# A change to a kernel

A Trainium2 kernel in raw Bass. Each change is traced through the code before it is run; then its result is given, and at the end why.

## The inputs

From the reference program:

~~~python
D_MODEL = 1024
BATCH = 1
SEQ = 2048
DEPTH = 1
DEC_BATCH = 8
DEC_SEQ = 8
PAST_LEN = 4096
PAGE_SIZE = 128
HEAD_DIM = 64
H_A = 4
H_B = 6
H_C = 6
D_A = H_A * HEAD_DIM
D_B = H_B * HEAD_DIM
D_C = H_C * HEAD_DIM
D_MIX = D_A + D_B + D_C
D_FF = 4 * D_MODEL
DILATIONS = ((128, 1), (512, 4), (2048, 16))
MAX_WINDOW = 2048
BLK = 128
MLSTM_CHUNK = 128
RMS_EPS = 1e-6
SB_BIAS_INIT = -8.0
PROJ_SIZES = (D_A, D_A, D_A, D_A, H_A, H_A, D_B, D_B, D_B, D_C, D_C, D_C)
PROJ_COLS = sum(PROJ_SIZES)
kernel_name = 'hymba_mlstm_dilated_stickbreaking_step'
_drawn_inputs = setup_inputs
def setup_inputs(seed: int = 0) -> dict:
    key = jax.random.key(seed)
    ks = jax.random.split(key, 24)
    nrm = jax.random.normal
    n_pages = PAST_LEN // PAGE_SIZE
    n_phys = (DEC_BATCH * n_pages * 5) // 4
    wb = min(MAX_WINDOW, PAST_LEN)
    page_table = jax.random.permutation(ks[9], n_phys)[:DEC_BATCH * n_pages]
    page_table = page_table.reshape(DEC_BATCH, n_pages).astype(jnp.int32)
    return {
        'x_prompt': nrm(ks[0], (BATCH, SEQ, D_MODEL), jnp.float32),
        'x_sample': nrm(ks[1], (DEC_BATCH, DEC_SEQ, D_MODEL), jnp.float32),
        'state_mlstm_c': 0.1 * nrm(ks[2], (DEPTH, DEC_BATCH, H_A, HEAD_DIM, HEAD_DIM), jnp.float32),
        'state_mlstm_n': 0.5 * nrm(ks[3], (DEPTH, DEC_BATCH, H_A, HEAD_DIM), jnp.float32),
        'state_mlstm_m': 0.5 * nrm(ks[4], (DEPTH, DEC_BATCH, H_A), jnp.float32),
        'cache_win_k': nrm(ks[5], (DEPTH, DEC_BATCH, wb, H_B, HEAD_DIM), jnp.float32),
        'cache_win_v': nrm(ks[6], (DEPTH, DEC_BATCH, wb, H_B, HEAD_DIM), jnp.float32),
        'cache_sb_k': nrm(ks[7], (DEPTH, n_phys, PAGE_SIZE, H_C, HEAD_DIM), jnp.float32),
        'cache_sb_v': nrm(ks[8], (DEPTH, n_phys, PAGE_SIZE, H_C, HEAD_DIM), jnp.float32),
        'page_table': page_table,
        'w_in': nrm(ks[10], (DEPTH, D_MODEL, PROJ_COLS), jnp.float32) * D_MODEL ** -0.5,
        'b_igate': 0.1 * nrm(ks[11], (DEPTH, H_A), jnp.float32),
        'b_fgate': 3.0 + 0.1 * nrm(ks[12], (DEPTH, H_A), jnp.float32),
        'b_sb': SB_BIAS_INIT + 0.1 * nrm(ks[21], (DEPTH, H_C), jnp.float32),
        'g_mlstm': 1.0 + 0.05 * nrm(ks[13], (DEPTH, D_A), jnp.float32),
        'w_out': nrm(ks[14], (DEPTH, D_MIX, D_MODEL), jnp.float32) * D_MIX ** -0.5,
        'g_pre_mix': 1.0 + 0.05 * nrm(ks[15], (DEPTH, D_MODEL), jnp.float32),
        'g_post_mix': 1.0 + 0.05 * nrm(ks[16], (DEPTH, D_MODEL), jnp.float32),
        'g_pre_mlp': 1.0 + 0.05 * nrm(ks[17], (DEPTH, D_MODEL), jnp.float32),
        'g_post_mlp': 1.0 + 0.05 * nrm(ks[18], (DEPTH, D_MODEL), jnp.float32),
        'w_up': nrm(ks[19], (DEPTH, D_MODEL, D_FF), jnp.float32) * D_MODEL ** -0.5,
        'w_down': nrm(ks[20], (DEPTH, D_FF, D_MODEL), jnp.float32) * D_FF ** -0.5,
    }
def setup_inputs(seed=0):
    import zlib
    import numpy as np
    out = dict(_drawn_inputs(seed))
    spreads = {}
    factors = {'b_sb': 8.0}
    for name, (base, spread) in spreads.items():
        noise = np.random.default_rng([zlib.crc32(name.encode()), seed]).standard_normal(out[name].shape)
        drawn = base * np.exp(spread * noise) if base else spread * noise
        out[name] = __import__('jax').numpy.asarray(drawn.astype(out[name].dtype))
    for name, factor in factors.items():
        out[name] = (out[name] * factor).astype(out[name].dtype)
    return out
~~~

## The kernel

This version passes the check below. Parts that the changes do not touch are left out, as marked.

~~~python
from contextlib import ExitStack
import concourse.bass as bass
from concourse import mybir
F32 = mybir.dt.float32
F32R = mybir.dt.float32r
I32 = mybir.dt.int32
ALU = mybir.AluOpType
ACT = mybir.ActivationFunctionType
AX = mybir.AxisListType
P = 128
D = 1024
KD = D // P
HD = 64
HA, HB, HC = 4, 6, 6
NA, NB, NC = HA * HD, HB * HD, HC * HD
SEQ = 2048
NT = SEQ // P
DB, DT = 8, 8
NS = DB * DT
# ... lines 20 to 22 left out
WIN = 2048
# ... lines 24 to 30 left out
QB = GF + HA
KB, VB = QB + NB, QB + 2 * NB
QC = QB + 3 * NB
# ... lines 34 to 36 left out
GA, GC, GB = 0, 4, 10
# ... lines 38 to 43 left out
    def sb(self, name, shape, dt=F32):
        return self.ctx.enter_context(self.nc.sbuf_tensor(f"{self.phase}_{name}", shape, dt))
    def ps(self, name, shape):
        return self.ctx.enter_context(self.nc.psum_tensor(f"{self.phase}_{name}", shape, F32))
    def sem(self, name):
        self.sems.append(self.nc.alloc_semaphore(f"{self.phase}_{name}"))
        return self.sems[-1]
# ... lines 51 to 61 left out
def project_phase(nc, A, S, O):
    TILES = NT + 1
    WIDE = 3 * NC
# ... lines 65 to 70 left out
        ident = m.sb("ident", [P, P])
# ... lines 72 to 74 left out
        PT = [m.sb(f"PT{i}", [P, WIDE]) for i in range(2)]
# ... lines 76 to 85 left out
        consts = m.sem("consts")
# ... lines 87 to 321 left out
def stick_prompt_phase(nc, A, S, O):
    CH = 512
    steps = [(g, c, k, max(3 - k, 0) * P) for g in range(3) for c in range(SEQ // CH) for k in range(4 * c + 4)]
    N = len(steps)
    first = [s for s in range(N) if steps[s][2] == 0]
    last = [s for s in range(N) if steps[s][2] == 4 * steps[s][1] + 3]
    LEAD, NB_ = 2, 6
    with ExitStack() as ctx:
# ... lines 330 to 332 left out
        K = [m.sb(f"K{i}", [P, SEQ]) for i in range(2)]
        V = [m.sb(f"V{i}", [P, SEQ // P, P]) for i in range(2)]
# ... lines 335 to 337 left out
        SL = [[m.sb(f"SL{h}{i}", [P, CH]) for i in range(2)] for h in range(2)]
        YS = [m.sb(f"YS{i}", [P, CH]) for i in range(2)]
        ident = m.sb("ident", [P, P])
# ... lines 341 to 346 left out
        YP = [m.ps(f"YP{i}", [P, CH]) for i in range(2)]
        consts = m.sem("consts")
        b_in = m.sem("b_in")
        q_in = [m.sem(f"q_in{i}") for i in range(2)]
        k_in = [m.sem(f"k_in{i}") for i in range(2)]
        v_in = [m.sem(f"v_in{i}") for i in range(2)]
# ... lines 353 to 536 left out
    nat = S["nat"][0:SEQ, QB:QC]
# ... lines 538 to 558 left out
        for trips, first, prev, rows, before in bodies:
# ... lines 560 to 570 left out
        KT = [m.sb(f"KT{i}", [P, 2, 3, P]) for i in range(4)]
        SM = [m.sb(f"SM{i}", [P, HB, 256]) for i in range(2)]
        PR = [m.sb(f"PR{i}", [P, HB, 256]) for i in range(2)]
        PT = [m.sb(f"PT{i}", [P, 3, 4, P]) for i in range(2)]
        OT = [m.sb(f"OT{i}", [P, OUTW]) for i in range(2)]
        nm = [m.sb(f"nm{i}", [P, HB]) for i in range(2)]
        mask = m.sb("mask", [P, 256])
        ident = m.sb("ident", [P, P])
        TP_ = m.ps("TP", [P, 2, 512])
        SP = [m.ps(f"SP{i}", [P, 3, 512]) for i in range(2)]
        consts = m.sem("consts")
# ... lines 582 to 733 left out
def dilated_merge_phase(nc, A, S, O):
    W = NB + 2 * HB
    G0 = NA // P
    with ExitStack() as ctx:
        m = Mem(nc, ctx, "pm")
        R = [m.sb(f"R{i}", [P, 3, W]) for i in range(2)]
# ... lines 740 to 742 left out
        den = [m.sb(f"den{i}", [P, 3, HB]) for i in range(2)]
# ... lines 744 to 746 left out
        ident = m.sb("ident", [P, P])
        YP = m.ps("YP", [P, 3, P])
        consts = m.sem("consts")
# ... lines 750 to 760 left out
        def _(pool):
# ... lines 762 to 765 left out
            pool.affine_select(out=ident[:, :], in_=ident[:, :], compare_op=ALU.not_equal, fill=1.0, base=0,
                               pattern=[[-1, P]], channel_multiplier=1).then_inc(consts, 1)
        @block.sync
        def _(sp):
            def load(t, s):
                sp.dma_start(R[s][:, :, :], S["br"][:, bass.ds(t * P, P), :].rearrange("b p c -> p b c")).then_inc(r_in[s], 16)
# ... lines 772 to 789 left out
        def _(dve):
# ... lines 791 to 793 left out
            with dve.Fori(0, NT // 2) as i:
                for s in range(2):
                    t = i * 2 + s
                    n = [0]
                    def then(ins, base=t * STEPS):
                        n[0] += 1
                        ins.then_inc(dv, 1)
                        dve.wait_ge(dv, base + n[0])
# ... lines 802 to 805 left out
                    dve.tensor_tensor(w[s][:, :, :], mxs, mx[s][:, 1:2, :].broadcast_to([P, 3, HB]), ALU.subtract).then_inc(wa_ok, 1)
# ... lines 807 to 818 left out
                    dve.tensor_copy(YT[s][:, :, :], YP[:, :, :]).then_inc(yc_ok, 1)
# ... lines 820 to 832 left out
def mlstm_chunks(nc, A, S, O, sample):
    R = NS if sample else P
    E1 = HD + 1
    with ExitStack() as ctx:
# ... lines 837 to 843 left out
        ident, tri, ones, last = (m.sb(x, [P, P]) for x in ("ident", "tri", "ones", "last"))
# ... lines 845 to 858 left out
        NU = m.sb("NU", [P, HA, E1])
# ... lines 860 to 886 left out
        ok = {x: m.sem(x + "_ok") for x in names}
# ... lines 888 to 903 left out
        def _(pool):
# ... lines 905 to 911 left out
            then(pool.affine_select(out=ident[:, :], in_=ident[:, :], compare_op=ALU.not_equal, fill=1.0, base=0,
                                    pattern=[[-1, P]], channel_multiplier=1))
# ... lines 914 to 917 left out
            then(pool.affine_select(out=tri[:, :], in_=tri[:, :], compare_op=ALU.is_ge, fill=0.0, base=0,
                                    pattern=[[1, P]], channel_multiplier=-1))
            then(pool.affine_select(out=mask[:, :], in_=mask[:, :], compare_op=ALU.is_ge, fill=NEG, base=0,
                                    pattern=[[-1, P]], channel_multiplier=1))
            if not sample:
                then(pool.affine_select(out=last[:, :], in_=last[:, :], compare_op=ALU.is_ge, fill=0.0, base=-(P - 1),
                                        pattern=[[0, P]], channel_multiplier=1))
            else:
                n = P // DT
                v = lambda x: x[:, :].rearrange("p (b t) -> p b t", t=DT)
                then(pool.affine_select(out=v(tri), in_=v(tri), compare_op=ALU.is_ge, fill=0.0, base=0,
                                        pattern=[[-DT, n], [0, DT]], channel_multiplier=1))
                then(pool.affine_select(out=v(mask), in_=v(mask), compare_op=ALU.is_ge, fill=NEG, base=DT - 1,
                                        pattern=[[DT, n], [0, DT]], channel_multiplier=-1))
                then(pool.affine_select(out=v(last), in_=v(last), compare_op=ALU.is_equal, fill=0.0, base=-(DT - 1),
                                        pattern=[[-DT, n], [0, DT]], channel_multiplier=1))
# ... lines 934 to 936 left out
                then(pool.affine_select(out=blk[:, :], in_=blk[:, :], compare_op=ALU.is_ge, fill=0.0, base=0,
                                        pattern=[[-DT, DB]], channel_multiplier=1))
                then(pool.affine_select(out=blk[:, :], in_=blk[:, :], compare_op=ALU.is_ge, fill=0.0, base=DT - 1,
                                        pattern=[[DT, DB]], channel_multiplier=-1))
                then(pool.affine_select(out=blast[:, :], in_=blast[:, :], compare_op=ALU.is_equal, fill=0.0, base=-(DT - 1),
                                        pattern=[[-DT, DB]], channel_multiplier=1))
                then(pool.affine_select(out=bcol[:, :, :], in_=bcol[:, :, :], compare_op=ALU.is_ge, fill=0.0, base=0,
                                        pattern=[[-DT, DB], [1, NS]], channel_multiplier=0))
                then(pool.affine_select(out=bcol[:, :, :], in_=bcol[:, :, :], compare_op=ALU.is_ge, fill=0.0, base=DT - 1,
                                        pattern=[[DT, DB], [-1, NS]], channel_multiplier=0))
            pool.sem_inc(ok["ready"], 1)
        @block.sync
        def _(sp):
# ... lines 950 to 953 left out
            if sample:
                sp.dma_start(C0[0:HD, :, :, :], A["state_c"].rearrange("b h e d -> e b h d")).then_inc(ok["w_in"], 16)
                sp.dma_start(C0[HD:E1, :, :, :], A["state_n"].rearrange("(a b) h d -> a b h d", a=1)).then_inc(ok["w_in"], 16)
                for q in range(DB):
                    sp.dma_start(mr[q * DT:(q + 1) * DT, :], A["state_m"][q:q + 1, :].broadcast_to([DT, HA])).then_inc(ok["w_in"], 16)
            def load(t, s):
                cols = bass.ds(t * P + row0, R)
                sp.dma_start(X[s][0:R, :], S["nat"][cols, 0:QB]).then_inc(x_in[s], 16)
                sp.dma_start(QT[s][:, :, :], S["qkT"][0:2, :, cols].rearrange("g p t -> p g t")).then_inc(x_in[s], 16)
                for h in range(2):
                    half = slice(h * HD, (h + 1) * HD)
                    sp.dma_start(KZ[s][half, h, :, :], S["qkT"][2:4, half, cols].rearrange("g p t -> p g t")).then_inc(x_in[s], 16)
# ... lines 966 to 1015 left out
        def _(dve):
# ... lines 1017 to 1037 left out
            def chunk(t, s):
# ... lines 1039 to 1074 left out
                if sample:
                    for b in range(DB):
                        dve.tensor_scalar(VM[:, b, :, :], VX[r, :, :], blk[r, b:b + 1], None, ALU.mult)
                        ins = dve.tensor_scalar(DS[:, b, :], EE[r, 0, :], blast[r, b:b + 1], None, ALU.mult)
                    ins.then_inc(ok["vm"], 1)
                run("num", tt(NU[r, :, :], pQ[r, :, :], bc(EX[r, 0, :], E1), ALU.mult), "inter", "wex")
                run("num2", tt(NU[r, :, :], NU[r, :, :], pI[r, :, :], ALU.add), "intra", "num")
                den = NU[r, :, HD:E1].rearrange("p h a -> p (h a)")
                run("den", lambda: dve.scalar_tensor_tensor(out=dn[r, :], in0=den, scalar=-1.0, in1=den, op0=ALU.mult, op1=ALU.max), "num2")
                run("den2", tt(dn[r, :], dn[r, :], EX[r, 1, :], ALU.max), "den")
                run("rden", lambda: dve.reciprocal(dn[r, :], dn[r, :]), "den2")
                run("h", tt(HH[r, :, :], NU[r, :, 0:HD], bc(dn[r, :], HD), ALU.mult), "rden")
                run("hsq", tt(HS[r, :, :], HH[r, :, :], HH[r, :, :], ALU.mult), "h")
                run("ssq", lambda: dve.reduce_sum(r1[r, :], HS[r, :, :], AX.X), "hsq")
                run("y1", tt(OG[r, :], OG[r, :], gm[r, :], ALU.mult), "og2")
                run("y2", tt(YY[r, :, :], HH[r, :, :], OG[r, :].rearrange("p (h e) -> p h e", e=HD), ALU.mult), "y1")
                run("y3", tt(YY[r, :, :], YY[r, :, :], bc(rs[r, :], HD), ALU.mult), "rsq", "y2")
                if not sample:
                    dve.wait_ge(ok["up"], n)
                    for h in range(HA):
                        half = slice(h % 2 * HD, (h % 2 + 1) * HD)
                        dve.scalar_tensor_tensor(out=CT[half, 0, h, :], in0=CT[half, 0, h, :], scalar=EE[half, 0, h:h + 1],
                                                 in1=pU[half, h, 0:E1], op0=ALU.mult, op1=ALU.add)
# ... lines 1098 to 1101 left out
            if sample:
                dve.wait_ge(x_in[0], 64)
                for g in range(2):
                    ins = dve.tensor_tensor(QM[:, g, :, :], QT[0][:, g, None, :].broadcast_to([P, DB, NS]), bcol[:, :, :], ALU.mult)
                ins.then_inc(ok["blkm"], 1)
            chunks(dve, chunk)
            if sample:
                dve.wait_ge(ok["vm"], 1)
                dve.wait_ge(ok["up"], 1)
                for half in range(4):
# ... lines 1112 to 1114 left out
                    for b in range(2):
                        ins = dve.tensor_tensor(C1[:, 2 * half + b, :, :], C0[:, 2 * half + b, :, :],
                                                dec[:, b, :, None].broadcast_to([E1, HA, HD]), ALU.mult)
# ... lines 1118 to 1128 left out
        def _(pe):
# ... lines 1130 to 1141 left out
            def chunk(t, s):
# ... lines 1143 to 1161 left out
                pe.matmul(pB[r, 16:16 + 2 * HA], last[r, 0:R], GM[r, :], start=True, stop=True).then_inc(ok["lastr"], 1)
# ... lines 1163 to 1185 left out
                    if half > 1:
                        pe.wait_ge(ok["num"], half)
                    for j in range(2):
                        for h in range(HA):
                            b = 2 * half + j
                            ins = pe.matmul(pC[0:E1, half % 2, (j * HA + h) * HD:(j * HA + h + 1) * HD], VM[:, b, h, :], KW[0:NS, h, :],
                                            start=True, stop=True)
                    ins.then_inc(ok["tail"], 1)
            else:
                pe.wait_ge(ok["done"], NT + 2)
                for h in range(HA):
                    ins = pe.transpose(pU[0:E1, h, :], CT[:, 0, h, :], ident[:, :])
                ins.then_inc(ok["tail"], 1)
def mlstm_phase(nc, A, S, O):
    mlstm_chunks(nc, A, S, O, False)
    mlstm_chunks(nc, A, S, O, True)
def window_masks():
    import math
    lg = [NEG, 0.0, math.log(2.0), math.log(3.0)]
    def count(d):
        return sum(0 <= d <= w and d % dil == 0 for w, dil in ((128, 1), (512, 4), (2048, 16)))
    cached = [256 * j + 16 * (p // 8) + p % 8 if j < 6 else 1536 + 128 * (j - 6) + p for j in range(10) for p in range(P)]
    row = [[lg[count(WIN + t - pos)] for pos in cached] + [lg[count(t - new)] for new in range(DT)] for t in range(DT)]
    rest = [0.0] * len(row[0])
    return ((row + row) + [rest] * (2 * DT)) * 3
def dilated_sample_phase(nc, A, S, O):
    PAIRS, HT_, TL, HW = 3, 2 * DT, 10, 32
    R, KEYS = PAIRS * HW, TL * P
    COLS_ = KEYS + DT
# ... lines 1215 to 1224 stand in the diff
        VN = m.sb("VN", [DT, DB, NB])
        QD = m.sb("QD", [P, DB, PAIRS, HW])
        MW = m.sb("MW", [R, COLS_])
        Z = [m.sb(f"Z{i}", [R, COLS_]) for i in range(2)]
        PT = [m.sb(f"PT{i}", [P, TL + 1, R]) for i in range(2)]
# ... lines 1230 to 1285 stand in the diff
                if b + 1 < DB:
                    keys(b + 1)
                act.wait_ge(ok["nm"], b + 1)
                act.activation(Z[s][:, :], Z[s][:, :], ACT.Exp, bias=nm[s][:, :], accum_out=den[s][:, :]).then_inc(ok["e"], 1)
                act.wait_ge(ok["pt"], 3 * b + 2)
                act.activation(PT[s][:, 4:8, :], PTP[1][:, 0:4 * R].rearrange("p (r c) -> p r c", c=R), ACT.Copy).then_inc(ok["ptc_a"], 1)
            act.wait_ge(ok["y"], 1)
            for c in range(2):
                act.dma_start(S["yT"][2:5, :, SEQ + c * NS:SEQ + (c + 1) * NS].rearrange("g p t -> p g t"), YA[:, :, :]).then_inc(y_out, 16)
            act.wait_ge(y_out, 32)
        @block.vector
        def _(dve):
            dve.memset(QD[:, :, :, :], 0.0).then_inc(ok["qdz"], 1)
            dve.wait_ge(ok["qdz"], 1)
            dve.wait_ge(ok["new_in"], 64)
            for h in range(2):
                half = slice(h * HD, (h + 1) * HD)
                ins = dve.tensor_scalar(QD[half, :, :, h * DT:(h + 1) * DT].rearrange("p b g t -> p g b t"),
# ... lines 1304 to 1320 stand in the diff
                dve.wait_ge(ok["z"], b + 1)
                if b >= 2:
                    dve.wait_ge(ok["pt"], 3 * (b - 1))
                dve.tensor_tensor_reduce(out=Z[s][:, :], in0=ZP[0:R, 0:COLS_], in1=MW[:, :], scale=1.0, scalar=-3e38,
                                         op0=ALU.add, op1=ALU.max, accum_out=mx[s][:, :]).then_inc(ok["zm"], 1)
                dve.wait_ge(ok["zm"], b + 1)
                dve.tensor_scalar(nm[s][:, :], mx[s][:, :], -1.0, None, ALU.mult).then_inc(ok["nm"], 1)
                if b + 1 < DB:
# ... lines 1329 to 1342 stand in the diff
                half = slice(h * HD, (h + 1) * HD)
                ins = dve.tensor_copy(YA[half, :, :].rearrange("p g (b t) -> p g b t", t=DT), fin[half, :, :, h * DT:(h + 1) * DT])
# ... lines 1345 to 1366 stand in the diff
                    for g in range(PAIRS):
                        pe.matmul(ZP[g * HW:(g + 1) * HW, a * P:(a + n) * P], QD[:, b, g, :], KT[b % 2][:, g, a * P:(a + n) * P], start=True, stop=True)
                for g in range(PAIRS):
                    ins = pe.matmul(ZP[g * HW:(g + 1) * HW, KEYS:COLS_], QD[:, b, g, :], KN[:, g, b * DT:(b + 1) * DT], start=True, stop=True)
                ins.then_inc(ok["z"], 1)
            def weights(b):
                s = b % 2
                pe.wait_ge(ok["e"], b + 1)
                for i, (a, n) in enumerate(TB):
                    if i == 0 and b:
# ... lines 1377 to 1412 stand in the diff
    NG, C = PAGES // NP, PAIRS * HT_
    N, HW = DB * NG, 32
    BANKS = 3
    FROM_ACT = (0, 2, 4)
    with ExitStack() as ctx:
        m = Mem(nc, ctx, "sc")
        table = m.sb("table", [1, DB * PAGES], I32)
        KP = [m.sb(f"KP{i}", [P, NP, NC]) for i in range(NG)]
        VP = [m.sb(f"VP{i}", [P, NP, NC]) for i in range(NG)]
        KT = [m.sb(f"KT{i}", [P, PAIRS, NP * P]) for i in range(2)]
        QL = m.sb("QL", [P, PAIRS, NS])
        KN = m.sb("KN", [P, PAIRS, NS])
        VN = m.sb("VN", [NS, NC])
        QD = m.sb("QD", [P, DB, PAIRS, HW])
        bsb = m.sb("bsb", [P, HC])
        BB = m.sb("BB", [P, NP, C])
        ZS = [m.sb(f"ZS{i}", [PAIRS * HW, 4 * P]) for i in range(2)]
        ZB = [m.sb(f"ZB{i}", [P, NP, C]) for i in range(2)]
        E = m.sb("E", [P, NP, C])
        L = [m.sb(f"L{i}", [P, NP, C]) for i in range(2)]
        SL = [m.sb(f"SL{i}", [P, NP + 1, C]) for i in range(2)]
        AR = m.sb("AR", [P, NP, C])
        T = [m.sb(f"T{i}", [P, NP, PAIRS, HW]) for i in range(2)]
        SI = m.sb("SI", [P, DB, C])
        YS = m.sb("YS", [P, DB, NC])
        YN = m.sb("YN", [P, DB, PAIRS, HT_])
        YA = m.sb("YA", [P, PAIRS, NS])
        maskn = m.sb("maskn", [NS, DB, HT_])
        ident = m.sb("ident", [P, P])
        fold = m.sb("fold", [P, HW])
        ntri = m.sb("ntri", [P, P])
        nones = m.sb("nones", [P, P])
        KTP = [m.ps(f"KTP{i}", [P, 4, P]) for i in range(BANKS)]
# ... lines 1446 to 1448 left out
        YP = m.ps("YP", [P, NC])
        consts = m.sem("consts")
# ... lines 1451 to 1453 left out
        new_in = m.sem("new_in")
        k_in = [m.sem(f"k_in{i}") for i in range(NG)]
        v_in = [m.sem(f"v_in{i}") for i in range(NG)]
# ... lines 1457 to 1460 left out
        kt_ps = m.sem("kt_ps")
        kt_a = m.sem("kt_a")
        kt_v = m.sem("kt_v")
# ... lines 1464 to 1481 left out
        qs, ks = S["qkT"][GC:GC + 3, :, SEQ:SEQ + NS], S["qkT"][GC + 3:GC + 6, :, SEQ:SEQ + NS]
        def copied(eng, u):
            a = sum((6 * (u // 6) + j) <= u for j in FROM_ACT) + len(FROM_ACT) * (u // 6)
            if u % 6 in FROM_ACT:
                eng.wait_ge(kt_a, a)
            else:
                eng.wait_ge(kt_v, u + 1 - a)
# ... lines 1489 to 1492 left out
        def load(eng, dst, src, landed, pages, q):
            for r in range(NP):
                eng.dma_start(dst[q][:, r, :], src[bass.ds(pages[NP - 1 - r], 1), :, :].rearrange("a p c -> p (a c)")).then_inc(landed[q], 16)
        @block.gpsimd
        def _(pool):
            pool.memset(ident[:, :], 0.0)
            pool.memset(fold[:, :], 0.0)
# ... lines 1500 to 1504 left out
            pool.affine_select(out=ident[:, :], in_=ident[:, :], compare_op=ALU.not_equal, fill=1.0, base=0,
                               pattern=[[-1, P]], channel_multiplier=1).then_inc(consts, 1)
            pool.affine_select(out=ntri[:, :], in_=ntri[:, :], compare_op=ALU.is_ge, fill=0.0, base=0,
                               pattern=[[-1, P]], channel_multiplier=1).then_inc(consts, 1)
            pool.wait_ge(consts, 3)
            new = maskn[:, :, :].rearrange("p b (h t) -> p b h t", h=2)
            pool.affine_select(out=new, in_=new, compare_op=ALU.is_ge, fill=NEG, base=0,
                               pattern=[[-DT, DB], [0, 2], [0, DT]], channel_multiplier=1).then_inc(consts, 1)
            pool.wait_ge(consts, 4)
            pool.affine_select(out=new, in_=new, compare_op=ALU.is_gt, fill=NEG, base=0,
                               pattern=[[DT, DB], [0, 2], [1, DT]], channel_multiplier=-1).then_inc(consts, 1)
            for c in range(P // HW):
                pool.wait_ge(consts, 5 + c)
                pool.affine_select(out=fold[:, :], in_=fold[:, :], compare_op=ALU.not_equal, fill=1.0, base=-c * HW,
                                   pattern=[[-1, HW]], channel_multiplier=1).then_inc(consts, 1)
            pool.wait_ge(t_in, 16)
            for q in range(NG):
                load(pool, VP, A["cache_sb_v"], v_in, pages_of(mybir.EngineType.Pool, 0, q), q)
            with pool.Fori(1, DB) as b:
                for q in range(NG):
                    pages = pages_of(mybir.EngineType.Pool, b, q)
                    wait_apart(pool, av_ok, b * NG + (q - NG + 1), passed_pool)
                    load(pool, VP, A["cache_sb_v"], v_in, pages, q)
        @block.sync
        def _(sp):
            sp.dma_start(table[:, :], A["page_table"].rearrange("(a b) j -> a (b j)", a=1)).then_inc(t_in, 16)
            sp.dma_start(QL[:, :, :], qs.rearrange("g p t -> p g t")).then_inc(new_in, 16)
            sp.dma_start(KN[:, :, :], ks.rearrange("g p t -> p g t")).then_inc(new_in, 16)
            sp.dma_start(VN[:, :], O["s_sv"]).then_inc(new_in, 16)
            sp.dma_start(bsb[:, :], row_bcast(A["b_sb"], P)).then_inc(new_in, 16)
            sp.wait_ge(t_in, 16)
            for q in range(NG):
                load(sp, KP, A["cache_sb_k"], k_in, pages_of(mybir.EngineType.SP, 0, q), q)
            with sp.Fori(1, DB) as b:
                for q in range(NG):
                    pages = pages_of(mybir.EngineType.SP, b, q)
                    wait_apart(sp, kt_ps, (b * NG + (q - NG)) * 6 + 6, passed)
                    load(sp, KP, A["cache_sb_k"], k_in, pages, q)
        @block.scalar
        def _(act):
# ... lines 1545 to 1551 left out
            act.activation(T[0][0:NS, :, :, 0:HT_], AR[0:NS, :, :].rearrange("p b (g c) -> p b g c", g=PAIRS), ACT.Exp).then_inc(setup_e, 1)
            def keys(n, j):
                act.wait_ge(kt_ps, n * 6 + j + 1)
                half, g = divmod(j, PAIRS)
                act.activation(KT[n % 2][:, g, half * 4 * P:(half + 1) * 4 * P], KTP[j % BANKS][:, :, :].rearrange("p r k -> p (r k)"),
                               ACT.Copy).then_inc(kt_a, 1)
            def logits(n, half):
# ... lines 1559 to 1561 left out
                act.activation(ZS[half][:, :], ZT[0:PAIRS * HW, :], ACT.Copy).then_inc(zs_ok, 1)
            def weights(n):
                act.wait_ge(ar_ok, n + 1)
                act.activation(T[n % 2][:, :, :, 0:HT_], AR[:, :, :].rearrange("p r (g c) -> p r g c", g=PAIRS), ACT.Exp).then_inc(a_ok, 1)
# ... lines 1566 to 1583 left out
            for half in range(2):
                act.wait_ge(yc_ok, 1)
                act.dma_start(S["yT"][5:8, :, SEQ + half * NS:SEQ + (half + 1) * NS].rearrange("g p t -> p g t"), YA[:, :, :]).then_inc(y_out, 16)
            act.wait_ge(y_out, 32)
        @block.vector
        def _(dve):
            dve.wait_ge(new_in, 64)
# ... lines 1591 to 1623 left out
            def keys(n, j):
                dve.wait_ge(kt_ps, n * 6 + j + 1)
                half, g = divmod(j, PAIRS)
                dve.tensor_copy(KT[n % 2][:, g, half * 4 * P:(half + 1) * 4 * P],
                                KTP[j % BANKS][:, :, :].rearrange("p r k -> p (r k)")).then_inc(kt_v, 1)
# ... lines 1629 to 1639 left out
            def output(b):
                dve.wait_ge(av_ok, (b + 1) * NG)
                dve.tensor_copy(YS[:, b, :], YP[:, :]).then_inc(ys_ok, 1)
# ... lines 1643 to 1645 left out
            for n in range(N):
# ... lines 1647 to 1655 left out
                src = SI[:, b, :] if q == 0 else SL[1 - s][:, NP, :]
                dve.tensor_copy(SL[s][:, 0, :], src).then_inc(s_ok, 1)
# ... lines 1658 to 1673 left out
            fin = KTP[0][:, :, :].rearrange("p r k -> p (r k)")[:, 0:PAIRS * DB * HT_].rearrange("p (g b c) -> p g b c", g=PAIRS, b=DB)
# ... lines 1675 to 1680 left out
        def _(pe):
# ... lines 1682 to 1694 left out
            def turn(n, banks):
                for j in banks:
                    u = 6 * n + j
                    if j == 0:
                        pe.wait_ge(k_in[n % NG], (n // NG + 1) * 16 * NP)
                    if u >= BANKS:
                        copied(pe, u - BANKS)
                    half, g = divmod(j, PAIRS)
                    for i in range(4):
                        ins = pe.transpose(KTP[j % BANKS][:, i, :], KP[n % NG][:, 4 * half + i, g * P:(g + 1) * P], ident[:, :])
                    ins.then_inc(kt_ps, 1)
# ... lines 1706 to 1728 left out
            def values(n):
                s, (b, q) = n % 2, divmod(n, NG)
                pe.wait_ge(v_in[q], (b + 1) * 16 * NP)
# ... lines 1732 to 1734 left out
                for quad in range(0, NP, 4):
                    for g in range(PAIRS):
                        for c in range(4):
                            ins = pe.matmul(YP[c * HW:(c + 1) * HW, g * P:(g + 1) * P], T[s][:, quad + c, g, :], VP[q][:, quad + c, g * P:(g + 1) * P],
                                            start=(q == 0 and quad == 0 and g == 0), stop=(q == NG - 1 and quad == NP - 4),
                                            skip_group_check=True)
# ... lines 1741 to 1760 left out
            fin = KTP[0][:, :, :].rearrange("p r k -> p (r k)")[:, 0:PAIRS * DB * HT_].rearrange("p (g b c) -> p g b c", g=PAIRS, b=DB)
# ... lines 1762 to 1765 left out
def mix_out_phase(nc, A, S, O):
    with ExitStack() as ctx:
# ... lines 1768 to 1774 left out
        ident = m.sb("ident", [P, P])
# ... lines 1776 to 1779 left out
        V = m.sb("V", [P, D])
# ... lines 1781 to 1791 left out
        consts = m.sem("consts")
# ... lines 1793 to 1808 left out
        TILES = NT + 1
        @block.sync
        def _(sp):
# ... lines 1812 to 1815 left out
            def load(t):
                s, cols = t % 2, slice(t * P, t * P + P)
                if t >= 2:
                    sp.wait_ge(yl_ok, t - 1)
                sp.dma_start(Y[s][:, :, :], S["yT"][:, :, cols].rearrange("g p t -> p g t")).then_inc(y_in[s], 16)
# ... lines 1821 to 1851 left out
        def _(pool):
# ... lines 1853 to 1855 left out
            pool.affine_select(out=ident[:, :], in_=ident[:, :], compare_op=ALU.not_equal, fill=1.0, base=0,
                               pattern=[[-1, P]], channel_multiplier=1).then_inc(consts, 1)
# ... lines 1858 to 1866 left out
        def _(act):
            act.wait_ge(consts, 3)
            for k in range(KD):
                act.wait_ge(w_in[k % 4], 16 * (k // 4 + 1))
                act.activation(WH[:, k, :], W[k % 4][:, :], ACT.Copy).then_inc(wh_ok, 1)
# ... lines 1872 to 1882 left out
        def _(dve):
# ... lines 1884 to 1893 left out
            for t in range(TILES):
                s = t % 2
                dve.wait_ge(root_ok, 2 * t + 1)
                dve.reciprocal(st[s][:, 2:3], st[s][:, 1:2]).then_inc(rec_ok, 1)
                dve.wait_ge(rec_ok, 2 * t + 1)
                dve.scalar_tensor_tensor(out=V[:, :], in0=Z[s][:, :, :].rearrange("p a b -> p (a b)"), scalar=st[s][:, 2:3],
                                         in1=g_post[:, :], op0=ALU.mult, op1=ALU.mult).then_inc(v_ok, 1)
# ... lines 1901 to 1904 left out
                dve.tensor_tensor(X1[s][:, :], V[:, :], X[s][:, :], ALU.add).then_inc(x1_ok, 1)
# ... lines 1906 to 1908 left out
                dve.reciprocal(st[s][:, 5:6], st[s][:, 4:5]).then_inc(rec_ok, 1)
                dve.wait_ge(rec_ok, 2 * t + 2)
                dve.tensor_scalar(XN[s][:, :], X1[s][:, :], st[s][:, 5:6], None, ALU.mult).then_inc(xn_ok, 1)
# ... lines 1912 to 1935 left out
            def turn(t):
                s = t % 2
                pe.wait_ge(xn_ok, t + 1)
                if t:
                    pe.wait_ge(h_ok, t)
                for k in range(KD):
                    ins = pe.transpose(HP[:, k // 4, (k % 4) * P:(k % 4 + 1) * P], XN[s][:, k * P:(k + 1) * P], ident[:, :])
                ins.then_inc(turned, 1)
# ... lines 1944 to 1948 left out
def mlp_phase(nc, A, S, O):
    CH = 424
    TOKENS = SEQ + NS
    NCH = -(-TOKENS // CH)
    N = [min(CH, TOKENS - c * CH) for c in range(NCH)]
# ... lines 1954 to 1967 left out
    with ExitStack() as ctx:
# ... lines 1969 to 1971 left out
        ident = m.sb("ident", [P, P])
# ... lines 1973 to 1983 left out
        R = [m.sb(f"R{i}", [P, CH]) for i in range(RT)]
# ... lines 1985 to 1988 left out
        consts = m.sem("consts")
# ... lines 1990 to 2288 left out
            def turn(c, q):
                off, rows, _ = tiles(c)[q]
                t = c * TQ + q
                pe.wait_ge(za_ok, c * 4 + 4)
                pe.wait_ge(zv_ok, c * 4 + 4)
                if c < NCH - 1 and q >= 2:
                    pe.wait_ge(zn_ok, t - 1)
                out = turned_tile(c, q)
                for k in range(KD):
                    ins = pe.transpose(out[0:rows, k // 4, (k % 4) * P:(k % 4 + 1) * P], HZ[:, k, off:off + rows], ident[:, :])
                ins.then_inc(turned, 1)
# ... lines 2300 to 2309 left out
def build(nc, A, O):
    S = {name: nc.dram_tensor(f"scratch_{name}", shape, F32).ap() for name, shape in (
# ... lines 2312 to 2352 left out
    arrays, A, O = {}, {}, {}
# ... lines 2354 to 2363 left out
~~~

## The check

Each version is built for the chip and then run in the instruction-level simulator with its race detector on. The run must end, and the outputs must be finite and agree with the reference within bounds. A version can fail by a data race, a semaphore race, a deadlock, NaN or inf, wrong values, a read of memory that it has not written, or a refusal by the build. The simulator fills memory that was never written with NaN and refuses most reads of bytes that still belong to an earlier tile.

## Change 1, to the kernel above

~~~diff
--- before.py
+++ after.py
@@ -1215,10 +1215,11 @@
     SPANS = ((0, 4), (4, 4), (8, 2))
     NBANK = PAIRS * len(SPANS)
     TB = ((0, 4), (4, 4), (8, 3))
+    NK, FA, FV = 3, (NBANK + 1) // 2, NBANK // 2
     with ExitStack() as ctx:
         m = Mem(nc, ctx, "sd")
-        K = [m.sb(f"K{i}", [P, TL, NB]) for i in range(2)]
-        V = [m.sb(f"V{i}", [P, TL, NB]) for i in range(2)]
+        K = [m.sb(f"K{i}", [P, TL, NB]) for i in range(NK)]
+        V = [m.sb(f"V{i}", [P, TL, NB]) for i in range(NK)]
         KT = [m.sb(f"KT{i}", [P, PAIRS, KEYS]) for i in range(2)]
         QL = m.sb("QL", [P, PAIRS, NS])
         KN = m.sb("KN", [P, PAIRS, NS])
@@ -1230,56 +1231,62 @@
         mx = [m.sb(f"mx{i}", [R, 1]) for i in range(2)]
         nm = [m.sb(f"nm{i}", [R, 1]) for i in range(2)]
         den = [m.sb(f"den{i}", [R, 1]) for i in range(2)]
-        rd = [m.sb(f"rd{i}", [R, 1]) for i in range(2)]
-        YS = m.sb("YS", [R, DB, NB])
+        rd = [m.sb(f"rd{i}", [HW, PAIRS]) for i in range(2)]
+        YS = [m.sb(f"YS{i}", [P, NB]) for i in range(2)]
+        YN = m.sb("YN", [HW, DB, PAIRS, P])
         YA = m.sb("YA", [P, PAIRS, NS])
         ident = m.sb("ident", [P, P])
+        fold = m.sb("fold", [P, HW])
         KTP = [m.ps(f"KTP{i}", [P, 4 * P]) for i in range(2)]
         ZP = m.ps("ZP", [P, 3 * 4 * P])
         PTP = [m.ps(f"PTP{i}", [P, 4 * P]) for i in range(2)]
         YP = m.ps("YP", [P, NB])
-        names = ["consts", "new_in", "qd", "qdz", "kt_ps", "kt_a", "kt_v", "z", "zm", "nm", "e", "pt", "ptc_a", "ptc_v", "rd", "av", "ys", "fin", "y"]
+        names = ["consts", "new_in", "qd", "qdz", "kt_ps", "kt_a", "kt_v", "z", "zm", "nm", "e", "pt", "ptc_a", "ptc_v", "rd", "av", "ys", "fold", "yn", "fin", "y"]
         ok = {x: m.sem(x + "_ok") for x in names}
         passed = m.sem("passed")
-        k_in = [m.sem(f"k_in{i}") for i in range(2)]
-        v_in = [m.sem(f"v_in{i}") for i in range(2)]
+        k_in = [m.sem(f"k_in{i}") for i in range(NK)]
+        v_in = [m.sem(f"v_in{i}") for i in range(NK)]
         y_out = m.sem("y_out")
         block = ctx.enter_context(nc.Block())
+        def load(eng, b, dst, src, landed):
+            seq = src[b, :, :]
+            far = seq[0:1536, :].rearrange("(j n r) c -> j n r c", j=6, r=16)
+            for j in range(6):
+                eng.dma_start(dst[b % NK][:, j, :], far[j, :, 0:8, :]).then_inc(landed[b % NK], 16)
+            eng.dma_start(dst[b % NK][:, 6:TL, :], seq[1536:WIN, :].rearrange("(j p) c -> p j c", p=P)).then_inc(landed[b % NK], 16)
         @block.gpsimd
         def _(pool):
-            pool.memset(ident[:, :], 0.0).then_inc(ok["consts"], 1)
+            pool.memset(ident[:, :], 0.0)
+            pool.memset(fold[:, :], 0.0).then_inc(ok["consts"], 1)
             pool.wait_ge(ok["consts"], 1)
             pool.affine_select(out=ident[:, :], in_=ident[:, :], compare_op=ALU.not_equal, fill=1.0, base=0,
                                pattern=[[-1, P]], channel_multiplier=1).then_inc(ok["consts"], 1)
+            for c in range(P // HW):
+                pool.wait_ge(ok["consts"], 2 + c)
+                pool.affine_select(out=fold[:, :], in_=fold[:, :], compare_op=ALU.not_equal, fill=1.0, base=-c * HW,
+                                   pattern=[[-1, HW]], channel_multiplier=1).then_inc(ok["consts"], 1)
+            for b in range(DB):
+                if b >= NK:
+                    pool.wait_ge(ok["av"], b - NK + 1)
+                load(pool, b, V, A["cache_win_v"], v_in)
         @block.sync
         def _(sp):
-            for g, x in ((GB, QL), (GB + 3, KN)):
-                sp.dma_start(x[:, :, :], S["qkT"][g:g + 3, :, SEQ:SEQ + NS].rearrange("g p t -> p g t")).then_inc(ok["new_in"], 16)
-            sp.dma_start(VN[:, :, :], S["nat"][SEQ:SEQ + NS, VB:QC].rearrange("(b t) c -> t b c", t=DT)).then_inc(ok["new_in"], 16)
-            sp.dma_start(MW[:, :], A["window_mask"]).then_inc(ok["new_in"], 16)
-            def load(b, dst, src, landed):
-                seq = src[b, :, :]
-                far = seq[0:1536, :].rearrange("(j n r) c -> j n r c", j=6, r=16)
-                for j in range(6):
-                    sp.dma_start(dst[b % 2][:, j, :], far[j, :, 0:8, :]).then_inc(landed[b % 2], 16)
-                sp.dma_start(dst[b % 2][:, 6:TL, :], seq[1536:WIN, :].rearrange("(j p) c -> p j c", p=P)).then_inc(landed[b % 2], 16)
             for b in range(DB):
-                if b >= 2:
-                    sp.wait_ge(ok["kt_ps"], (b - 1) * NBANK)
-                load(b, K, A["cache_win_k"], k_in)
-                if b >= 2:
-                    sp.wait_ge(ok["av"], b - 1)
-                load(b, V, A["cache_win_v"], v_in)
+                if b >= NK:
+                    sp.wait_ge(ok["kt_ps"], (b - NK + 1) * NBANK)
+                load(sp, b, K, A["cache_win_k"], k_in)
         @block.scalar
         def _(act):
+            for g, x in ((GB, QL), (GB + 3, KN)):
+                act.dma_start(x[:, :, :], S["qkT"][g:g + 3, :, SEQ:SEQ + NS].rearrange("g p t -> p g t")).then_inc(ok["new_in"], 16)
+            act.dma_start(MW[:, :], A["window_mask"]).then_inc(ok["new_in"], 16)
+            act.dma_start(VN[:, :, :], S["nat"][SEQ:SEQ + NS, VB:QC].rearrange("(b t) c -> t b c", t=DT)).then_inc(ok["new_in"], 16)
             act.preload_act_table_set("natural_log_exp_and_others")
             def keys(b):
-                for i in range(NBANK):
-                    u = b * NBANK + i
-                    if u % 2 == 0:
-                        g, (a, n) = i // 3, SPANS[i % 3]
-                        act.wait_ge(ok["kt_ps"], u + 1)
-                        act.activation(KT[b % 2][:, g, a * P:(a + n) * P], KTP[0][:, 0:n * P], ACT.Copy).then_inc(ok["kt_a"], 1)
+                for i in range(0, NBANK, 2):
+                    g, (a, n) = i // 3, SPANS[i % 3]
+                    act.wait_ge(ok["kt_ps"], b * NBANK + i + 1)
+                    act.activation(KT[b % 2][:, g, a * P:(a + n) * P], KTP[0][:, 0:n * P], ACT.Copy).then_inc(ok["kt_a"], 1)
             keys(0)
             for b in range(DB):
                 s = b % 2
@@ -1304,17 +1311,20 @@
                                         QL[half, :, :].rearrange("p g (b t) -> p g b t", t=DT), SCALE, None, ALU.mult)
             ins.then_inc(ok["qd"], 1)
             def keys(b):
-                for i in range(NBANK):
-                    u = b * NBANK + i
-                    if u % 2 == 1:
-                        g, (a, n) = i // 3, SPANS[i % 3]
-                        dve.wait_ge(ok["kt_ps"], u + 1)
-                        dve.tensor_copy(KT[b % 2][:, g, a * P:(a + n) * P], KTP[1][:, 0:n * P]).then_inc(ok["kt_v"], 1)
+                for i in range(1, NBANK, 2):
+                    g, (a, n) = i // 3, SPANS[i % 3]
+                    dve.wait_ge(ok["kt_ps"], b * NBANK + i + 1)
+                    dve.tensor_copy(KT[b % 2][:, g, a * P:(a + n) * P], KTP[1][:, 0:n * P]).then_inc(ok["kt_v"], 1)
             def output(b):
-                s = b % 2
                 dve.wait_ge(ok["av"], b + 1)
+                if b >= 2:
+                    dve.wait_ge(ok["fold"], b - 1)
+                dve.tensor_copy(YS[b % 2][:, :], YP[:, :]).then_inc(ok["ys"], 1)
+            def divide(b):
+                dve.wait_ge(ok["fold"], b + 1)
                 dve.wait_ge(ok["rd"], b + 1)
-                dve.tensor_scalar(YS[:, b, :], YP[0:R, :], rd[s][:, :], None, ALU.mult).then_inc(ok["ys"], 1)
+                dve.tensor_tensor(YN[:, b, :, :], KTP[1][0:HW, 0:NB].rearrange("p (g c) -> p g c", g=PAIRS),
+                                  rd[b % 2][:, :, None].broadcast_to([HW, PAIRS, P]), ALU.mult).then_inc(ok["yn"], 1)
             keys(0)
             for b in range(DB):
                 s = b % 2
@@ -1329,14 +1339,16 @@
                     keys(b + 1)
                 if b:
                     output(b - 1)
-                dve.wait_ge(ok["e"], b + 1)
-                dve.reciprocal(rd[s][:, :], den[s][:, :]).then_inc(ok["rd"], 1)
                 dve.wait_ge(ok["pt"], 3 * b + 1)
                 dve.tensor_copy(PT[s][:, 0:4, :], PTP[0][:, 0:4 * R].rearrange("p (r c) -> p r c", c=R)).then_inc(ok["ptc_v"], 1)
                 dve.wait_ge(ok["pt"], 3 * b + 3)
                 dve.tensor_copy(PT[s][0:DT, 10, :], PTP[0][0:DT, 2 * R:3 * R])
                 dve.tensor_copy(PT[s][:, 8:10, :], PTP[0][:, 0:2 * R].rearrange("p (r c) -> p r c", c=R)).then_inc(ok["ptc_v"], 1)
+                if b:
+                    divide(b - 1)
+                dve.reciprocal(rd[s][:, :], PTP[1][0:HW, 4 * R:4 * R + PAIRS]).then_inc(ok["rd"], 1)
             output(DB - 1)
+            divide(DB - 1)
             dve.wait_ge(ok["fin"], 1)
             fin = PTP[1][:, 0:PAIRS * DB * HT_].rearrange("p (g b c) -> p g b c", g=PAIRS, b=DB)
             for h in range(2):
@@ -1345,22 +1357,21 @@
             ins.then_inc(ok["y"], 1)
         @block.tensor
         def _(pe):
-            pe.wait_ge(ok["consts"], 2)
-            def turn(b, some):
-                for i in some:
-                    u = b * NBANK + i
-                    if i == 0:
-                        pe.wait_ge(k_in[b % 2], (b // 2 + 1) * 112)
-                    if u >= 2:
-                        pe.wait_ge(ok["kt_a" if u % 2 == 0 else "kt_v"], u // 2)
+            pe.wait_ge(ok["consts"], 6)
+            def turn(b):
+                pe.wait_ge(k_in[b % NK], (b // NK + 1) * 112)
+                for i in range(NBANK):
+                    if i >= 2 or b:
+                        pe.wait_ge(ok["kt_v" if i % 2 else "kt_a"], b * (FV if i % 2 else FA) + i // 2)
+                    if i == 1 and b >= 3:
+                        pe.wait_ge(ok["yn"], b - 2)
                     g, (a, n) = i // 3, SPANS[i % 3]
                     for j in range(n):
-                        ins = pe.transpose(KTP[u % 2][:, j * P:(j + 1) * P], K[b % 2][:, a + j, g * P:(g + 1) * P], ident[:, :])
+                        ins = pe.transpose(KTP[i % 2][:, j * P:(j + 1) * P], K[b % NK][:, a + j, g * P:(g + 1) * P], ident[:, :])
                     ins.then_inc(ok["kt_ps"], 1)
             def logits(b):
-                last = (b + 1) * NBANK
-                pe.wait_ge(ok["kt_a"], (last + 1) // 2)
-                pe.wait_ge(ok["kt_v"], last // 2)
+                pe.wait_ge(ok["kt_a"], (b + 1) * FA)
+                pe.wait_ge(ok["kt_v"], (b + 1) * FV)
                 if b:
                     pe.wait_ge(ok["zm"], b)
                 for a, n in SPANS:
@@ -1377,36 +1388,55 @@
                         pe.wait_ge(ok["ptc_v"], 2 * b)
                     if i == 1 and b:
                         pe.wait_ge(ok["ptc_a"], b)
+                        pe.wait_ge(ok["rd"], b)
                     if i == 2:
                         pe.wait_ge(ok["ptc_v"], 2 * b + 1)
                     for j in range(n):
                         c = slice((a + j) * P, min((a + j + 1) * P, COLS_))
                         w = c.stop - c.start
                         ins = pe.transpose(PTP[i % 2][0:w, j * R:(j + 1) * R], Z[s][:, c], ident[0:R, 0:R])
+                    if i == 1:
+                        for g in range(PAIRS):
+                            ins = pe.matmul(PTP[1][0:HW, 4 * R + g:4 * R + g + 1], ident[0:R, g * HW:(g + 1) * HW], den[s][:, :], start=True, stop=True)
                     ins.then_inc(ok["pt"], 1)
             def values(b):
                 s = b % 2
-                pe.wait_ge(v_in[s], (b // 2 + 1) * 112)
+                pe.wait_ge(v_in[b % NK], (b // NK + 1) * 112)
                 pe.wait_ge(ok["ptc_v"], 2 * b + 2)
                 pe.wait_ge(ok["ptc_a"], b + 1)
                 if b:
                     pe.wait_ge(ok["ys"], b)
-                for j in range(TL):
-                    pe.matmul(YP[0:R, :], PT[s][:, j, :], V[s][:, j, :], start=(j == 0), stop=False)
-                pe.matmul(YP[0:R, :], PT[s][0:DT, TL, :], VN[:, b, :], start=False, stop=True).then_inc(ok["av"], 1)
+                for quad in range(0, TL + 1, 4):
+                    for g in range(PAIRS):
+                        for j in range(quad, min(quad + 4, TL + 1)):
+                            n = P if j < TL else DT
+                            v = V[b % NK][:, j, g * P:(g + 1) * P] if j < TL else VN[:, b, g * P:(g + 1) * P]
+                            c = j % 4
+                            ins = pe.matmul(YP[c * HW:(c + 1) * HW, g * P:(g + 1) * P], PT[s][0:n, j, g * HW:(g + 1) * HW], v,
+                                            start=(quad == 0 and g == 0), stop=(j + 4 > TL), skip_group_check=True)
+                ins.then_inc(ok["av"], 1)
+            def folded(b):
+                pe.wait_ge(ok["ys"], b + 1)
+                pe.wait_ge(ok["kt_v"], min(b + 3, DB) * FV)
+                if b:
+                    pe.wait_ge(ok["yn"], b)
+                pe.matmul(KTP[1][0:HW, 0:NB], fold[:, :], YS[b % 2][:, :], start=True, stop=True).then_inc(ok["fold"], 1)
             pe.wait_ge(ok["qd"], 1)
-            turn(0, range(NBANK))
+            turn(0)
             for b in range(DB):
                 logits(b)
                 if b + 1 < DB:
-                    turn(b + 1, range(NBANK))
+                    turn(b + 1)
                 weights(b)
+                if b:
+                    folded(b - 1)
                 values(b)
-            pe.wait_ge(ok["ys"], DB)
+            folded(DB - 1)
+            pe.wait_ge(ok["yn"], DB)
             fin = PTP[1][:, 0:PAIRS * DB * HT_].rearrange("p (g b c) -> p g b c", g=PAIRS, b=DB)
             for g in range(PAIRS):
                 for b in range(DB):
-                    ins = pe.matmul(fin[:, g, b, :], YS[:, b, g * P:(g + 1) * P], ident[0:R, g * HW:g * HW + HT_], start=True, stop=True)
+                    ins = pe.matmul(fin[:, g, b, :], YN[0:HT_, b, g, :], ident[0:HT_, 0:HT_], start=True, stop=True)
             ins.then_inc(ok["fin"], 1)
 def stick_sample_phase(nc, A, S, O):
     NP, PAIRS, HT_ = 8, 3, 2 * DT
~~~

### Trace

1. The hunks, in order.
- Constants: NK=3, and with NBANK=9, FA=5 and FV=4. K and V go to three slots.
- rd becomes [32,3], YS two [128,384] slots, YN [32,8,3,128] and fold [128,32] are new. Semaphores fold and yn are new; k_in and v_in have three each.
- Pool builds fold and loads V; sync loads only K; the scalar queue loads QL, KN, MW, VN.
- ACT and DVE `keys` split by `i` parity instead of `u`.
- DVE: `output` copies YP to YS; `divide` writes YN from KTP[1]; rd is the reciprocal of PTP[1] columns 384..386.
- PE: `turn`, `logits`, `weights` (den matmuls), `values` (four 32-column tiles), `folded` into KTP[1], and `fin` from YN.

2. Space. K and V: 6×15360 = 92160 B. KT 30720, QL and KN 1536, VN 12288, QD 3072, MW and Z 15456, PT 8448, YS 3072, YN 12288, the rest about 1.5 KB. The sum is about 180.5 KB, under the roughly 208 KiB usable. PSUM stays at 2+3+2+1 = 8 banks.

3. Setup. The fold memset increments consts to 1, the ident select to 2, and the four fold selects wait 2, 3, 4, 5 and end at 6. `pe.wait_ge(ok["consts"], 6)` matches. The ident memset has no increment. It precedes the fold memset whose completion is awaited, and every core works on its own 16 partitions in both, so each core finishes ident before fold. The fold value is 1 where p = 32c+h, over all c. new_in receives four increments of 16, and DVE waits 64 before it writes the scaled QL into QD; PE waits qd, so KN and VN are covered.

4. Slots of three. K at b=3 waits kt_ps 9, the end of turn(0); b=7 waits 45, the end of turn(4), the previous user of slot 1. V at b=3 waits av 1. Seven DMAs give 112 per load, and `(b // NK + 1) * 112` gives 112 for b=0..2, 224 for 3..5, 336 for 6 and 7. A later load of a slot starts only after its earlier wait was met, so no increments mix.

5. KTP banks. ACT takes i=0,2,4,6,8 from KTP[0], DVE 1,3,5,7 from KTP[1]. At b=1, i=0 waits kt_a 5; i=1 waits kt_v 4; i=3 waits 5. Each is the preceding read of that bank. `logits` waits 5(b+1) and 4(b+1), all copies.
KTP[1] is also written by `folded`. folded(b-1) in trip b waits kt_v min(b+2,8)*4, the reads of turn(b+1): trip 1 waits 12, which keys(0..2) supply before output(0); trip 7 waits 32. It waits yn b-1 for the earlier divide. Does turn overwrite a fold still being read? turn(3) in trip 2 follows folded(0), and `if i == 1 and b >= 3` waits yn 1, divide(0). turn(7) waits yn 5, divide(4), while the last fold issued by trip 5 is folded(4). It closes; turn(1) and turn(2) precede any fold.

6. Deadlock. Trip 1: PE runs logits(1), turn(2), weights(1), folded(0), values(1). DVE runs zm, nm, keys(2), output(0), the PTP[0] copies, divide(0), reciprocal(1). weights(1) at i=1 waits rd 1, done at the end of DVE's trip 0; i=2 waits ptc_v 3, DVE's first copy, placed before divide(0). folded(0) waits ys 1, from output(0), which needs av 1 from values(0). divide(0) needs fold 1, which does not wait on divide(0). values(1) waits ptc_v 4, also before divide. In trip 3, output(2) waits fold 1, from PE's trip 1. At the end output(7) needs fold 6 and av 8; folded(7) needs ys 8 and yn 7; divide(7) needs fold 8. No cycle.

7. YS and rd reuse. YS[0] is rewritten by output(2) after fold 1, the reader of batch 0. rd[0] is rewritten at b=2; divide(0) finished before, because turn(3) waited yn 1 ahead of weights(2). divide waits rd, so its same-engine read sees landed data.

8. The den matmuls. `ident[0:R, g*HW:(g+1)*HW]` is [96,32] and den is [96,1], so column g is den[32g+m], matching [HW,PAIRS]. Columns 384..386 fit the 512-column bank. Each has start and stop set; the Trainium skill's PSUM page says start clears bits over the bank and quadrant but leaves the data, so the transposes at columns 0..383 survive. The increment sits on the last of the three. `e` covers den's write; den[s] is rewritten two trips later, behind zm, z and PE order.

9. Values. YP quadrants c=0..3 take j=c, c+4, c+8. Only quad 0, g=0 has start; g=1 and g=2 find cleared bits in that quadrant and overwrite. Quad 4 and 8 add. c=3 ends at j=7, and `j + 4 > TL` is true from 7 on. All 128 rows are written before the YS copy. The unused rows of each 32 come from zero QD columns with mask 0, so they are finite. VN and PT at j=10 use 8 partitions each. Pairs align: PT columns 32g with V columns 128g.

10. Folding, division and the end. fold.T @ YS gives [32,384]; YN multiplies by rd, one value per row and g, broadcast over the 128 columns. One input is PSUM and one SBUF, which is legal. fin is YN[0:16].T with a 16×16 identity, [128,16], into PTP[1], after yn 8; that follows rd 8, and values(7) followed ptc_a 8, so both readers are done.

11. PTP[1] now has two readers. ACT copies columns 0..383 after pt 3b+2; DVE reads 384..386 after pt 3b+3, with no wait on ptc_a. The next write waits both ptc_a and rd, so no write races a read. Two reads alter no bytes, yet the skill's PSUM page counts ACT and DVE reads in one bank × quadrant at once as a collision, and no semaphore orders them. Can they overlap in time? pt 3b+3 needs ptc_v 2b+1 and three more transposes after the den matmuls, then DVE makes two PSUM copies (and from b=1 divide, behind folded) before the reciprocal. ACT's one 384-column copy starts at 3b+2, with its queue waiting there, and by the skill's cycle table takes about (172+384)/1.2 = 463 ns. DVE's copies alone take about (120+96 + 120+192)/0.96 = 550 ns. Overlap is unlikely in a run; a checker that flags unordered reads would still object.

12. Weighing. Counts, shapes, slots and waits agree, and no cycle appears. The riskiest new access is the fold in KTP[1], closed by `pe.wait_ge(ok["yn"], b - 2)` and the kt_v wait in `folded`. The residual risk is the unordered ACT and DVE read of the PTP[1] bank, a B if it counts. A pass is expected.

Verdict before the run: it passes the check (chance of passing: 76 in 100).

### Result

The version failed with a data race.

~~~text
PsumBankConflict: PSUM bank conflict (core 0): DVE READ(sd_PTP1) and the earlier Activation READ(sd_PTP1) both use PSUM bank 6, partitions 0-31, and nothing orders them: the earlier instruction is Activation instruction #1626 and engine DVE is only synchronized with Activation instructions through #1625.
Prior Instruction I-16237 : ACT Activation wait:S[sd_pt_ok]>=2 out=[dt.float32@sd_PT0_set+384:[[1056, 128], [1, 384]]] in=[dt.float32@sd_PTP1_set:[[512, 128], [1, 384]], 0, 1, 0] func=ActivationFunctionType.Copy  update:S[sd_ptc_a_ok]++1
Current Instruction I-16362 : DVE Reciprocal out=[dt.float32@sd_rd0_set:[[3, 32], [1, 3]]] in=[dt.float32@sd_PTP1_set+384:[[512, 32], [1, 3]]]  update:S[sd_rd_ok]++1
~~~

## Trying a fix

Step 11 of the trace found this pair. The message shows it in batch 0: ACT's copy of `PTP[1]`, #1626, waits `pt` 2, while DVE's reciprocal is synchronized only through #1625. The reciprocal must wait for that batch's `ptc_a`; the other printed banks shared between engines have their waits.

~~~diff
--- before.py
+++ after.py
@@ -1347,4 +1347,5 @@
                 if b:
                     divide(b - 1)
+                dve.wait_ge(ok["ptc_a"], b + 1)
                 dve.reciprocal(rd[s][:, :], PTP[1][0:HW, 4 * R:4 * R + PAIRS]).then_inc(ok["rd"], 1)
             output(DB - 1)
~~~

ACT increments `ptc_a` once per batch, on completion of its copy, so `b + 1` orders the two reads. That copy needs `pt` 3b+2 and earlier ACT work, none of which waits for this reciprocal's `rd`, so no cycle arises. The next write of `PTP[1]` already waits for both `ptc_a` and `rd`. The remaining risk is a later fault that the first one hid, such as in the folding or the four-quadrant accumulation; the recount found none. Chance of passing: 88 in 100.

The patched version passed the check.

The run confirms that `dve.wait_ge(ok["ptc_a"], b + 1)` closes the reported race, and the check finds no second fault behind it; the patched version was not run on a chip. The patch cures the fault. It gives up the chance for DVE's reciprocal to overlap ACT's copy of the same batch, and nothing else of the change. The printed lines show no other place to mend.

## Why change 1 failed

The deciding rule comes from the message and the Trainium skill's PSUM page: two engines on one bank and quadrant need an order, even for two reads of disjoint columns.

Before the change the reciprocal read `den` in SBUF, after waiting `e`. Inside the loop over batches only ACT read `PTP[1]`; DVE read it only at the end, through `fin`.

On a chip an overlap would raise `PSUM_COLLISION` and could give wrong data; whether the two reads overlap there is not run.

The trace in hindsight. Step 11 found the exact pair: "with no wait on ptc_a", and "no semaphore orders them". It then asked whether the reads overlap in time and set 463 ns for ACT against 550 ns for DVE. The arithmetic is right. The difference of 87 ns leaves out the time from `pt` 3b+2 to `pt` 3b+3, which adds to the margin, but no margin from a cycle table is an order. The skill's ScalarE page, with 186 ns + 0.833·N, gives about 506 ns for the same 384 columns and shrinks that difference to about 44 ns. Trip 0 has no `divide`, so the margin is thinnest there.

Step 11 even said that a checker which flags unordered reads "would still object". The check as stated includes a race detector, and a data race fails it. Step 12's claim that the waits agree is false for this pair, which has none, and so is the expectation of a pass. It called the fault residual and named the fold in `KTP[1]` as the riskiest access instead; that one is ordered by the lines it quotes together with the `yn` wait in `folded`, which step 5 counts. Steps 5 and 6 hold on recount.

To carry over. When a change packs a second result into a PSUM bank that another engine reads, require a semaphore chain between the two engines' accesses wherever they share a 32-partition quadrant of that bank, reads and disjoint columns included; an estimate of their timing does not close it.
